# A change to a kernel

A Trainium2 kernel in Tile for eight cores. Each change is traced through the code before it is run; then its result is given, and at the end why.

## The inputs

From the reference program:

~~~python
D_MODEL = 1024
BATCH = 1
SEQ = 256
DEPTH = 2
EPS = 1e-6
MIX_DIM = D_MODEL
CONV_DIM = MIX_DIM // 2
CONV_GROUPS = 8
CONV_K = 3
LSTM_HEADS = 4
LSTM_DIM = MIX_DIM - CONV_DIM
LSTM_DH = LSTM_DIM // LSTM_HEADS
CHUNK = 128
OFF_XIN = 0
OFF_B = OFF_XIN + CONV_DIM
OFF_C = OFF_B + CONV_DIM
OFF_Q = OFF_C + CONV_DIM
OFF_K = OFF_Q + LSTM_DIM
OFF_V = OFF_K + LSTM_DIM
OFF_O = OFF_V + LSTM_DIM
OFF_IF = OFF_O + LSTM_DIM
IN_COLS = OFF_IF + 2 * LSTM_HEADS
N_MEM = 256
X_HEADS = 4
X_DH = D_MODEL // X_HEADS
P_HEADS = 8
N_KEYS = 128
N_EXPERTS = N_KEYS * N_KEYS
P_QDIM = 256
P_HALF = P_QDIM // 2
TOPK = 16
PEER_BLOCK = 128
kernel_name = 'hybrid_conv_mlstm_peer_block'
_drawn_inputs = setup_float32
def setup_float32(seed: int = 0) -> dict:
    key = jax.random.key(0)
    ks = jax.random.split(key, 24)
    def nrm(k, shape, scale):
        return jax.random.normal(k, shape, jnp.float32) * scale
    x = nrm(ks[0], (BATCH, SEQ, D_MODEL), 1.0)
    mem = nrm(ks[1], (BATCH, N_MEM, D_MODEL), 1.0)
    g_mix = 1.0 + nrm(ks[2], (DEPTH, D_MODEL), 0.02)
    w_in = nrm(ks[3], (DEPTH, D_MODEL, IN_COLS), D_MODEL ** -0.5)
    b_i = nrm(ks[4], (DEPTH, LSTM_HEADS), 0.1)
    b_f = 3.0 + nrm(ks[5], (DEPTH, LSTM_HEADS), 0.1)
    b_if = jnp.concatenate([b_i, b_f], axis=-1)
    conv_w = nrm(ks[6], (DEPTH, CONV_K, CONV_DIM), CONV_K ** -0.5)
    conv_b = nrm(ks[7], (DEPTH, CONV_DIM), 0.02)
    g_head = 1.0 + nrm(ks[8], (DEPTH, LSTM_DIM), 0.02)
    w_out = nrm(ks[9], (DEPTH, MIX_DIM, D_MODEL), MIX_DIM ** -0.5)
    g_xattn = 1.0 + nrm(ks[10], (DEPTH, D_MODEL), 0.02)
    g_mem = 1.0 + nrm(ks[11], (DEPTH, D_MODEL), 0.02)
    w_xq = nrm(ks[12], (DEPTH, D_MODEL, D_MODEL), D_MODEL ** -0.5)
    w_xk = nrm(ks[13], (DEPTH, D_MODEL, D_MODEL), D_MODEL ** -0.5)
    w_xv = nrm(ks[14], (DEPTH, D_MODEL, D_MODEL), D_MODEL ** -0.5)
    w_xo = nrm(ks[15], (DEPTH, D_MODEL, D_MODEL), D_MODEL ** -0.5)
    g_ffn = 1.0 + nrm(ks[16], (DEPTH, D_MODEL), 0.02)
    w_pq = nrm(ks[17], (DEPTH, D_MODEL, P_HEADS * P_QDIM), D_MODEL ** -0.5)
    sub_keys = nrm(ks[18], (DEPTH, P_HEADS, 2, N_KEYS, P_HALF), P_HALF ** -0.5)
    u_experts = nrm(ks[19], (DEPTH, N_EXPERTS, D_MODEL), D_MODEL ** -0.5)
    v_experts = nrm(ks[20], (DEPTH, N_EXPERTS, D_MODEL), 0.25)
    g_final = 1.0 + nrm(ks[21], (D_MODEL,), 0.02)
    return {'x': x, 'mem': mem, 'g_mix': g_mix, 'w_in': w_in, 'b_if': b_if, 'conv_w': conv_w,
            'conv_b': conv_b, 'g_head': g_head, 'w_out': w_out, 'g_xattn': g_xattn, 'g_mem': g_mem,
            'w_xq': w_xq, 'w_xk': w_xk, 'w_xv': w_xv, 'w_xo': w_xo, 'g_ffn': g_ffn, 'w_pq': w_pq,
            'sub_keys': sub_keys, 'u_experts': u_experts, 'v_experts': v_experts, 'g_final': g_final}
def setup_float32(seed=0):
    import zlib
    import numpy as np
    out = dict(_drawn_inputs(seed))
    spreads = {}
    factors = {'g_xattn': 7.31, 'g_mem': 5.779, 'g_final': 7.542, 'g_ffn': 3.146}
    for name, (base, spread) in spreads.items():
        noise = np.random.default_rng([zlib.crc32(name.encode()), seed]).standard_normal(out[name].shape)
        drawn = base * np.exp(spread * noise) if base else spread * noise
        out[name] = __import__('jax').numpy.asarray(drawn.astype(out[name].dtype))
    for name, factor in factors.items():
        out[name] = (out[name] * factor).astype(out[name].dtype)
    return out
def setup_inputs():
    return {k: jnp.asarray(v).astype(jnp.bfloat16) for k, v in setup_float32(0).items()}
~~~

## The kernel

This version passes the check below. Parts that the changes do not touch are left out, as marked.

~~~python
import concourse.bass as bass
import concourse.tile as tile
from concourse import mybir
ALL = ("core_a", "core_b", "hbm")
PAIR = ("core_a", "core_b")
BF = mybir.dt.bfloat16
F32 = mybir.dt.float32
HF = mybir.dt.float16
U32 = mybir.dt.uint32
I32 = mybir.dt.int32
OP = mybir.AluOpType
AF = mybir.ActivationFunctionType
AX = mybir.AxisListType
GROUPS = [list(range(8))]
EPS = 1e-6
T = 256
BLOCKS = [(0, 0, 1, 16), (16, 1, 1, 8), (24, 2, 2, 5), (34, 4, 4, 3), (46, 8, 8, 1)]
def input_shard_spec():
    return {
        "g_xattn": (None, ALL),
        "g_ffn": (None, ALL),
        "g_final": (ALL,),
# ... lines 23 to 35 left out
def kernel(tc, ins, outs):
    nc = tc.nc
    out = outs[0]
    V, S, P, PE, SP = nc.vector, nc.scalar, nc.gpsimd, nc.tensor, nc.sync
# ... lines 40 to 49 left out
    ):
        def ps(nm="ps"):
            return pp.tile([128, 512], F32, name=nm, tag="ps")
        def psf(nm="psf"):
            return pfl.tile([128, 512], F32, name=nm, tag="fill")
        def ptilef(nm="trf"):
            return pfl.tile([128, 1024], BF, name=nm, tag="fill")
        fillers = []
        NU = 10
        NV = 7
        def fill(ns):
            while ns > 0 and fillers:
                try:
                    ns -= next(fillers[0])
                except StopIteration:
                    fillers.pop(0)
            if ns > 0:
                warm(ns)
        def finish(gen):
            while gen in fillers:
                fill(100)
        def warm(ns):
            pw = psf("warm")
            for _ in range(max(1, int(ns) // 480)):
                PE.matmul(pw[:], lhsT=ones_bf[:], rhs=wide[:], start=True, stop=True)
        bulk = []
        hold = []
        def load(out, in_, depth=3):
            d = SP.dma_start(out=out, in_=in_)
            if hold:
                tc.add_manual_dep(d.ins, hold.pop().ins.name, mybir.DependencyInfo(mybir.DependencyClass.Sync, mybir.DependencyReason.DATA), reason="load after the exchange")
            if len(bulk) >= 3:
                tc.add_manual_dep(d.ins, bulk[-depth].ins.name, mybir.DependencyInfo(mybir.DependencyClass.Sync, mybir.DependencyReason.DATA), reason="load pacing")
            bulk.append(d)
            return d
        def ptile(nm="tr", dt=BF):
            return pt.tile([128, 1024], dt, name=nm, tag="tr")
# ... lines 87 to 90 left out
        par = pid_pe % 2
        half = bass.ds(par * 128, 128)
        mhalf = bass.ds(128 - par * 128, 256)
        x_full = ap.tile([128, 2, 1024], BF, name="x_full", tag="gat", bufs=2)
        S.dma_start(out=x_full[:, 0, :], in_=ins["x"][0, 0:128, :])
        P.dma_start(out=x_full[:, 1, :], in_=ins["x"][0, 128:256, :])
        g0 = cp.tile([8, 128], BF, name="g0")
        S.dma_start(out=g0[:], in_=ins["g_mix"][0:1, :].rearrange("o (k d) -> (o k) d", d=128))
        x_sb = cp.tile([128, 2, 128], BF, name="x_sb")
        gvec = cp.tile([32, 128], BF, name="gvec")
        V.memset(gvec[:], 0.0)
        S.dma_start(out=gvec[2:4, :], in_=ins["g_xattn"][:, :])
        S.dma_start(out=gvec[4:6, :], in_=ins["g_ffn"][:, :])
        gfin = cp.tile([1, 128], BF, name="gfin")
        gfb = cp.tile([128, 128], BF, name="gfb")
        vecs = cp.tile([64, 128], BF, name="vecs")
        V.memset(vecs[:], 0.0)
        bif_row = cp.tile([1, 2, 2], BF, name="bif_row")
        def load_vecs():
            own = bass.ds(pid * 128, 128)
            SP.dma_start(out=gvec[1:2, :], in_=ins["g_mix"][1:2, own])
            SP.dma_start(out=bif_row[0:1], in_=ins["b_if"][:, :].rearrange("l (q h) -> l q h", h=4)[:, :, bass.ds(head, 1)].rearrange("l q o -> o l q"))
            SP.dma_start(out=gfin[:], in_=ins["g_final"][:].rearrange("(a d) -> a d", a=1))
            SP.dma_start(out=x_sb[:], in_=ins["x"][0][:, own].rearrange("(a p) d -> p a d", p=128))
            SP.dma_start(out=vecs[7:9, :], in_=ins["g_head"][:, :])
            SP.dma_start(out=vecs[9:15, 0:64], in_=ins["conv_w"][:, :, :].rearrange("l k c -> (l k) c"))
            SP.dma_start(out=vecs[15:17, 0:64], in_=ins["conv_b"][:, :])
            SP.dma_start(out=vecs[17:33, :], in_=ins["g_mem"][:, :].rearrange("l (k d) -> (l k) d", d=128))
        def load_kxn(pool, nm, src, n, eng, tag=None):
            t = pool.tile([128, 8, n], BF, name=nm, tag=tag or nm)
            step = 8 if n < 256 else 4
            for k in range(0, 8, step):
                load(t[:, k : k + step, :], src[k * 128 : k * 128 + step * 128, :].rearrange("(k p) n -> p k n", p=128))
            return t
        def load_win(l):
            t = wp.tile([128, 8, 712], BF, name=f"win{l}", tag="win")
            win[l] = t
            w = ins["w_in"][l]
            groups = [
                [(448, 128, head * 128 + 2560), (576, 8, 3584)],
                [(192, 128, head * 128 + 1536), (320, 128, head * 128 + 2048)],
                [(584, 128, head * 128 + 3072)],
                [(0, 64, pid * 64), (64, 64, pid * 64 + 1024), (128, 64, pid * 64 + 512)],
            ]
            for g in groups:
                for o, n, c in g:
                    load(t[:, :, o : o + n], w[:, (bass.ds(c, n) if n == 128 or n == 64 else slice(c, c + n))].rearrange("(k p) n -> p k n", p=128))
                yield
        def load_wo(l):
            t = wp.tile([128, 4, 128], BF, name=f"wout{l}", tag="wout")
            load(t[:], ins["w_out"][l, 512:1024, :].rearrange("(k p) n -> p k n", p=128))
            return t
        win = [None, None]
        def load_mid(l, stg):
            w = {}
            w["wk"] = load_kxn(stg, f"wk{l}", ins["w_xk"][l], 256, SP)
            w["wv"] = load_kxn(stg, f"wv{l}", ins["w_xv"][l], 256, SP)
            yield w
            w["wq"] = load_kxn(wp, f"wq{l}", ins["w_xq"][l], 256, SP, tag="wq")
            w["wxo"] = load_kxn(wp, f"wxo{l}", ins["w_xo"][l], 128, SP, tag="wxo")
            yield w
            w["wpq"] = load_kxn(stg, f"wpq{l}", ins["w_pq"][l], 256, SP)
            w["keys"] = stg.tile([128, 2, 128], BF, name=f"keys{l}")
            load(w["keys"][:], ins["sub_keys"][l, 0].rearrange("p k c -> k p c"))
            yield w
        LNEXP = "natural_log_exp_and_others"
        S.preload_act_table_set(LNEXP)
        ident = cp.tile([128, 128], BF, name="ident")
        V.memset(ident[:], 0.0)
        P.affine_select(out=ident[:], in_=ident[:], compare_op=OP.not_equal, fill=1.0, base=0, pattern=[[-1, 128]], channel_multiplier=1)
        ident16 = cp.tile([128, 128], HF, name="ident16")
        V.tensor_copy(ident16[:], ident[:])
        identf = cp.tile([128, 128], F32, name="identf")
        V.tensor_copy(identf[:], ident[:])
        onesf = cp.tile([128, 128], F32, name="onesf")
        V.memset(onesf[:], 1.0)
        tri = cp.tile([128, 128], F32, name="tri")
        P.affine_select(out=tri[:], in_=onesf[:], compare_op=OP.is_ge, fill=0.0, base=0, pattern=[[1, 128]], channel_multiplier=-1)
        cmask = cp.tile([128, 384], BF, name="cmask")
        V.memset(cmask[:, 0:256], 0.0)
        V.memset(cmask[:, 256:384], -1e30)
        P.affine_select(out=cmask[:, 128:256], in_=cmask[:, 128:256], compare_op=OP.is_ge, fill=-1e30, base=0, pattern=[[1, 128]], channel_multiplier=-1)
        ones_bf = cp.tile([128, 128], BF, name="ones_bf")
        V.memset(ones_bf[:], 1.0)
        wide = cp.tile([128, 512], BF, name="wide")
        V.memset(wide[:], 1.0)
        iota_i = cp.tile([128, 256], I32, name="iota_i")
        P.iota(iota_i[:], pattern=[[1, 256]], base=0, channel_multiplier=0)
        iota_bf = cp.tile([128, 128], HF, name="iota_bf")
        V.tensor_copy(iota_bf[:], iota_i[:, 0:128])
        cols = cp.tile([128, 64], F32, name="cols")
        gcols = cp.tile([128, 8], F32, name="gcols")
        bif = cp.tile([128, 2, 2], F32, name="bif")
        taps = cp.tile([64, 6, 64], BF, name="taps")
        def make_cols():
            trv = ptile("trv")
            PE.transpose(trv[:, 0:64], vecs[:], ident[0:64, 0:64])
            PE.transpose(trv[:, 64:96], gvec[:], ident[0:32, 0:32])
            V.tensor_copy(cols[:], trv[:, 0:64])
            V.tensor_copy(gcols[:, 1:6], trv[:, 65:70])
            ps0 = ps("psbif")
            PE.matmul(ps0[:, 0:4], lhsT=ones_bf[0:1, :], rhs=bif_row[:].rearrange("p l q -> p (l q)"), start=True, stop=True)
            V.tensor_copy(bif[:].rearrange("p l q -> p (l q)"), ps0[:, 0:4])
        def make_taps():
            for i in range(6):
                V.tensor_scalar(taps[:, i, :], ident[0:64, 0:64], cols[0:64, 9 + i : 10 + i], None, OP.mult)
        iota8 = cp.tile([128, 128, 8], HF, name="iota8")
        code = cp.tile([128, 54], U32, name="code")
        def make_iotas():
            V.tensor_copy(iota8[:], iota_i[:, 0:128, None].broadcast_to([128, 128, 8]))
            code_i = iota_i[:].rearrange("p (i j) -> p i j", i=16)
            for o, i0, ni, nj in BLOCKS:
                V.tensor_copy(code[:, o : o + ni * nj].rearrange("p (i j) -> p i j", i=ni), code_i[:, i0 : i0 + ni, 0:nj].bitcast(U32))
        turn = [0]
        def broadcast(*items):
            turn[0] += 1
            with tc.collective(replica_groups=GROUPS, shared_outs=[i[0] for i in items], sems=len(items), stream=turn[0] % 4) as cc:
                incs = [cc.remote_dma_broadcast_einops(dst, src, remote_sem=sem, **{kind: pat}) for sem, (dst, src, kind, pat) in zip(cc.sems, items)]
                for sem, inc, item in zip(cc.sems, incs, items):
                    cc.wait_inc(sem, inc, acquire=[item[0]])
        nonef = cp.tile([1, 1], F32, name="nonef")
        V.memset(nonef[:], -1.0)
        epsc = cp.tile([128, 1], F32, name="epsc")
        V.memset(epsc[:], EPS)
        def rsqrt(dst, src, scale):
            S.activation(dst, src, AF.Ln, bias=epsc[:], scale=scale)
            S.activation(dst, dst, AF.Exp, scale=-0.5)
        def norm_gather(xT, gcol, nm, lo=False, own=False):
            items, parts = [], []
            def spread(nm, make):
                dst = ap.tile([128, 8, 128 if own else T], HF, name=nm, tag="xgT", bufs=2)
                src = ap.tile([128, 4, T], HF, name=nm[:2] + "o", tag="gat", bufs=2) if own else sp.tile([128, 1, T], HF, name=nm[:2])
                make(src[:, 0])
                if own:
                    V.tensor_copy(src[:, 1:4], src[:, 0:1].broadcast_to([128, 3, T]))
                    items.append((dst[:], src[:].rearrange("p g (h t) -> p (g h) t", h=2), "rearrange", "R p S f -> S p R f"))
                else:
                    items.append((dst[:], src[:, 0], "repeat", "R p f -> S p R f"))
                parts.append(dst)
                return src[:, 0]
            xg = spread(f"xgT_{nm}", lambda d: V.tensor_scalar(d, xT, gcol, None, OP.mult))
            if lo:
                spread(f"xlT_{nm}", lambda d: V.scalar_tensor_tensor(d, xT, gcol, xg, OP.mult, OP.subtract))
            item, part = sumsq(xT)
            items.append(item)
            broadcast(*items)
            return parts, part
        def sumsq(xT):
            sq = sp.tile([128, T], HF, name="sq")
            S.activation(sq[:], xT, AF.Square)
            p1 = ps("p1")
            PE.matmul(p1[0:1, 0:T], lhsT=ones_bf[:, 0:1], rhs=sq[:], start=True, stop=True)
            row = sp.tile([1, 2, T], BF, name="ssrow")
            S.copy(row[:, 0], p1[0:1, 0:T])
            V.tensor_tensor(row[:, 1], p1[0:1, 0:T], row[:, 0], OP.subtract)
            part = sp.tile([8, 2, T], BF, name="sspart")
            return (part[:].rearrange("p h t -> p (h t)"), row[:].rearrange("p h t -> p (h t)"), "repeat", "R p f -> S (R p) f"), part
        def rstd_of(part, bc=True, halves=(0, 1), own=False):
            p2 = ps("p2")
            n = len(halves)
            rs = sp.tile([128, T + 130], F32, name="rs")
# ... lines 252 to 264 left out
            if not own:
                rsqrt(rs[:, 2 : 2 + T], p3[:, 0:T], 1.0 / 1024)
                return rs[:, 2 : 2 + T], rs[:, 0:n]
            e = T + 128
            return rs[:, 2 : 2 + T], rs[:, 0:n], rs[:, 2 + T : 2 + e], lambda: rsqrt(rs[:, 2 : 2 + e], p3[:, 0:e], 1.0 / 1024)
        def proj(dst, w, lo, n, parts, start=True, stop=True):
            for h, xp in enumerate(parts):
                for k in range(8):
                    PE.matmul(dst, lhsT=w[:, k, lo : lo + n], rhs=xp[:, k, :], start=(start and h == 0 and k == 0), stop=(stop and h == len(parts) - 1 and k == 7))
        def proj_t(dst, w, lo, n, parts, a):
            for h, xp in enumerate(parts):
                for k in range(8):
                    PE.matmul(dst, lhsT=xp[:, k, a * 128 : a * 128 + 128], rhs=w[:, k, lo : lo + n], start=(h == 0 and k == 0), stop=(h == len(parts) - 1 and k == 7))
        rsm = cp.tile([128, 2], F32, name="rsm")
        memT = cp.tile([128, 8, T], BF, name="memT")
        rsmb = cp.tile([128, T], F32, name="rsmb")
        def load_mem(mem_sb):
            for a in range(2):
                load(mem_sb[:, a, :], ins["mem"][0, a * 128 : a * 128 + 128, :])
        scaled = [None, None]
        def scale_mem(l, stg=None):
            mg = wp.tile([128, 8, T], HF, name=f"mg{l}", tag="gs", bufs=2)
            ml = wp.tile([128, 8, T], HF, name=f"ml{l}", tag="gs", bufs=2)
            scaled[l] = mg, ml
            for k in range(8):
                gm = cols[:, 17 + 8 * l + k : 18 + 8 * l + k]
                if l == 0:
                    P.tensor_scalar(mg[:, k, :], memT[:, k, :], gm, None, OP.mult)
                    mf = stg.tile([128, T], F32, name="mf", bufs=2)
                    P.tensor_scalar(mf[:], memT[:, k, :], gm, None, OP.mult)
                    P.tensor_tensor(ml[:, k, :], mf[:], mg[:, k, :], OP.subtract)
                else:
                    S.activation(mg[:, k, :], memT[:, k, :], AF.Copy, scale=gm)
                    V.scalar_tensor_tensor(ml[:, k, :], memT[:, k, :], gm, mg[:, k, :], OP.mult, OP.subtract)
        def prep_gen(l, w, dst, stg, ug, lead):
            mg, ml = scaled[l]
            kT = wp.tile([128, 2, 2, T], HF, name=f"kT{l}", tag="kT")
            kf = stg.tile([128, 2, T], F32, name="kf", tag="wT", bufs=2)
            for b in range(2):
                pk = psf("pk")
                for h, xp in enumerate([mg, ml]):
                    for k in range(8):
                        PE.matmul(pk[:, 0:T], lhsT=w["wk"][:, k, b * 128 : b * 128 + 128], rhs=xp[:, k, :], start=(h == 0 and k == 0), stop=(h == 1 and k == 7))
                    yield 1050
                V.tensor_tensor(kf[:, b], pk[:, 0:T], rsmb[:], OP.mult)
# ... lines 310 to 312 left out
            vh = wp.tile([128, 2, 256], HF, name=f"vh{l}", tag="vh")
            for a in range(2):
                pv = psf("pv")
                proj_t(pv[:, 0:256], w["wv"], 0, 256, [mg], a)
                yield 1050
                S.activation(vh[:, a, :], pv[:, 0:256], AF.Copy, scale=rsm[:, a : a + 1])
# ... lines 319 to 321 left out
            kyT = stg.tile([128, 2, 128], BF, name="kyT")
            wTs = []
            for p in range(2):
# ... lines 325 to 327 left out
                wT = stg.tile([128, 1024], BF, name="wT", tag="wT", bufs=2)
# ... lines 329 to 340 left out
            wr = wp.tile([128, 8, 256], HF, name=f"wr{l}", tag="wr")
# ... lines 342 to 360 left out
        def load_u(l, i):
            uns.append(usp.tile([128, 1024], BF, name="un"))
            load(uns[-1][:], ins["u_experts"][l, i * 128 : i * 128 + 128, :], 3 - l)
        def u_gen(l, uT, vt):
            def load_v(j):
                load(vt[:, j, :], ins["v_experts"][l, j * 128 : j * 128 + 128, :], 3 - l)
            for j in range(NV):
                load_v(j)
            for i in range(16):
# ... lines 370 to 374 left out
                un = uns.pop(0)
                tru = ptilef("tru")
                for k in range(8):
                    PE.transpose(tru[:, k * 128 : k * 128 + 128], un[:, k * 128 : k * 128 + 128], ident[:])
                yield 540
                for h in range(2):
                    dst = uT[:, 4 * h : 4 * h + 4, i * 128 : i * 128 + 128]
                    src = tru[:, 512 * h : 512 * h + 512].rearrange("p (k e) -> p k e", k=4)
                    if h == 0 and evac_dve[0]:
                        V.tensor_copy(dst, src)
                    else:
                        S.copy(dst, src)
                udone[l] = i + 1
        def first_norm(w, stg, mem_sb):
            hi = ap.tile([128, 8, T], HF, name="xgT_mix0", tag="xgT", bufs=2)
            lo = ap.tile([128, 8, T], HF, name="xlT_mix0", tag="xgT", bufs=2)
            trg = ptile("trg")
            PE.transpose(trg[:, 0:8], g0[:], ident[0:8, 0:8])
            g0c = cp.tile([128, 8], F32, name="g0c")
            V.tensor_copy(g0c[:], trg[:, 0:8])
            xts = []
            for kg in range(2):
                t = ptilef("trx")
                for kk in range(4):
                    for a in range(2):
                        k = 4 * kg + kk
                        PE.transpose(t[:, kk * 256 + a * 128 : kk * 256 + a * 128 + 128], x_full[:, a, k * 128 : k * 128 + 128], ident[:])
                xts.append(t)
            for k in range(8):
                src = xts[k // 4][:, (k % 4) * 256 : (k % 4) * 256 + 256]
                S.activation(hi[:, k, :], src, AF.Copy, scale=g0c[:, k : k + 1])
                V.scalar_tensor_tensor(lo[:, k, :], src, g0c[:, k : k + 1], hi[:, k, :], OP.mult, OP.subtract)
            pvs = [ps("pvg"), psf("pvg1")]
            warm(1000)
            for h, xp in enumerate((hi, lo)):
                for a in range(2):
                    for k in range(8):
                        PE.matmul(pvs[a][:, 0:136], lhsT=xp[:, k, a * 128 : a * 128 + 128], rhs=w[:, k, 448:584], start=(h == 0 and k == 0), stop=(h == 1 and k == 7))
                if h == 0:
                    for a in range(2):
                        trm = ptilef("trm") if a == 0 else ptile("trm1")
                        for k in range(8):
                            PE.transpose(trm[:, k * 128 : k * 128 + 128], mem_sb[:, a, k * 128 : k * 128 + 128], ident[:])
                        V.tensor_copy(memT[:, :, a * 128 : a * 128 + 128], trm[:].rearrange("p (k t) -> p k t", k=8))
            junk = stg.tile([128, 1024], BF, name="junk", tag="wT", bufs=2)
            ssx = cp.tile([128, 2], F32, name="ssx")
            for a in range(2):
                S.activation(junk[:], x_full[:, a, :], AF.Square, accum_out=ssx[:, a : a + 1])
            rs = sp.tile([128, T + 130], F32, name="rs")
            rsqrt(rs[:, 0:2], ssx[:], 1.0 / 1024)
            make_cols()
            scale_mem(0, stg)
            rdiag = stg.tile([128, 256], F32, name="rdiag")
            def wide_rstd():
                for a in range(2):
                    V.tensor_scalar(rdiag[:, a * 128 : a * 128 + 128], identf[:], rs[:, a : a + 1], None, OP.mult)
                p3 = ps("p3")
                for a in range(2):
                    PE.matmul(p3[:, a * 128 : a * 128 + 128], lhsT=onesf[:], rhs=rdiag[:, a * 128 : a * 128 + 128], start=True, stop=True)
                PE.matmul(p3[:, 256:384], lhsT=onesf[:], rhs=rdiag[:, half], start=True, stop=True)
                V.tensor_copy(rs[:, 2:386], p3[:, 0:384])
            def mem_norm():
                ssm = cp.tile([128, 2], F32, name="ssm")
                junk = stg.tile([128, 1024], BF, name="junk", tag="wT", bufs=2)
                for a in range(2):
                    S.activation(junk[:], mem_sb[:, a, :], AF.Square, accum_out=ssm[:, a : a + 1])
                rsqrt(rsm[:], ssm[:], 1.0 / 1024)
                rdm = stg.tile([128, 2, 128], F32, name="rdm")
                pm = psf("pm")
                for a in range(2):
                    V.tensor_scalar(rdm[:, a, :], identf[:], rsm[:, a : a + 1], None, OP.mult)
                    PE.matmul(pm[:, a * 128 : a * 128 + 128], lhsT=onesf[:], rhs=rdm[:, a, :], start=True, stop=True)
                V.tensor_copy(rsmb[:], pm[:, 0:256])
            def residual():
                trx = ptile("trx0")
                for a in range(2):
                    PE.transpose(trx[:, a * 128 : a * 128 + 128], x_sb[:, a, :], ident[:])
                x0 = sp.tile([128, T], F32, name="xT", bufs=2)
                V.tensor_copy(x0[:], trx[:, 0:256])
                return x0[:]
            return (hi, lo), pvs, (rs[:, 2 : 2 + T], rs[:, 0:2], rs[:, 2 + T : 130 + T]), wide_rstd, mem_norm, residual
        def mixer(l, xT, stg, mem_sb):
            w = win[l]
            evac_dve[0] = True
            if l == 0:
                xgT, pvs, (rstd, rcol, rown), wide_rstd, mem_norm, residual = first_norm(w, stg, mem_sb)
                pva = [(pvs[0], 0), (pvs[1], 0)]
            else:
                xgT, part = norm_gather(xT, gcols[:, l : l + 1], f"mix{l}")
                fill(2100)
                pv = ps("pvg")
                pva = [(pv, 0), (pv, 256)]
                for a in range(2):
                    proj_t(pv[:, a * 256 : a * 256 + 136], w, 448, 136, xgT, a)
                rstd, rcol, rown, wide_rstd = rstd_of(part, own=True)
            gt = sp.tile([128, 2, 2], F32, name="gt")
            for a, (pv, o) in enumerate(pva):
                V.scalar_tensor_tensor(gt[:, :, a], pv[:, bass.ds(o + 128 + head_v, 2, step=4)], rcol[:, a : a + 1], bif[:, l, :], OP.mult, OP.add)
            nf = sp.tile([128, 2], F32, name="nf")
            V.tensor_scalar(nf[:], gt[:, 1, :], -1.0, 80.0, OP.mult, OP.min)
            lf = sp.tile([128, 2], F32, name="lf")
            S.activation(lf[:], nf[:], AF.Exp)
            S.activation(lf[:], lf[:], AF.Ln, bias=1.0)
            if l == 1:
                wide_rstd()
            ni = sp.tile([128, 2], F32, name="ni")
            V.tensor_scalar(ni[:], gt[:, 0, :], -1.0, None, OP.mult)
            lsf = sp.tile([128, 2], F32, name="lsf")
            V.scalar_tensor_tensor(lsf[:], lf[:], -1.0, gt[:, 1, :], OP.mult, OP.min)
            pqk = ps("pqk")
            own = [xp[:, :, half] for xp in xgT]
            proj(pqk[:, 0:128], w, 192, 128, own)
            if l == 0:
                wide_rstd()
            proj(pqk[:, 256:512], w, 320, 128, xgT)
            qT = sp.tile([128, 128], HF, name="qT")
            V.scalar_tensor_tensor(qT[:], pqk[:, 0:128], 128.0 ** -0.5, rown, OP.mult, OP.mult)
            kT = sp.tile([128, T], HF, name="kTm")
            V.tensor_tensor(kT[:], pqk[:, 256:512], rstd, OP.mult)
            vv = sp.tile([128, 2, 128], HF, name="vv")
            for a, (pv, o) in enumerate(pva):
                V.tensor_scalar(vv[:, a, :], pv[:, o : o + 128], rcol[:, a : a + 1], None, OP.mult)
            pr = ps("prow")
            for a in range(2):
                r = pr[0:1, a * 128 : a * 128 + 128]
                PE.matmul(r, lhsT=ni[:, a : a + 1], rhs=identf[:], start=True, stop=False)
                if a == 1:
                    PE.matmul(r, lhsT=lsf[:, 0:1], rhs=onesf[:], start=False, stop=False)
                PE.matmul(r, lhsT=lsf[:, a : a + 1], rhs=tri[:], start=False, stop=True)
            prb = ps("prb")
            PE.matmul(prb[0:1, 0:128], lhsT=lsf[:, 0:1], rhs=tri[:], start=True, stop=True)
            PE.matmul(prb[0:1, 128:256], lhsT=lsf[:, 0:1], rhs=onesf[:], start=True, stop=False)
            PE.matmul(prb[0:1, 128:256], lhsT=lsf[:, 1:2], rhs=tri[:], start=False, stop=True)
            nmrow = sp.tile([1, 256], F32, name="mrow")
            V.tensor_tensor_scan(nmrow[:], pr[0:1, 0:256], wide[0:1, 0:256], 0.0, OP.min, OP.mult)
            crow = sp.tile([1, 256], F32, name="crow")
            S.copy(crow[:], pr[0:1, 0:256])
            erow = sp.tile([1, 256], F32, name="nb")
            V.tensor_tensor(erow[:], nmrow[:], prb[0:1, 0:256], OP.subtract)
            V.tensor_scalar(erow[:], erow[:], 42.0, None, OP.min)
            if l == 0:
                mem_norm()
                xT = residual()
            po = ps("po")
            proj(po[:, 0:128], w, 584, 128, own)
            pss = ps("pss")
            for a in range(2):
                PE.matmul(pss[:, a * 128 : a * 128 + 128], lhsT=kT[:, a * 128 : a * 128 + 128], rhs=qT[:], start=True, stop=True)
            for a in range(2):
                PE.matmul(pss[:, 384 + a : 385 + a], lhsT=crow[:, a * 128 : a * 128 + 128], rhs=nonef[:], start=True, stop=True)
            ccol = sp.tile([128, 2], F32, name="ccol")
            S.copy(ccol[:], pss[:, 384:386])
            pd = ps("pd")
            PE.matmul(pd[:, 0:256], lhsT=ident[:], rhs=cmask[:, mhalf], start=True, stop=False)
            PE.matmul(pd[:, 0:256], lhsT=onesf[0:1, :], rhs=nmrow[:, None, half].broadcast_to([1, 2, 128]), start=False, stop=True)
            dw = sp.tile([128, 256], F32, name="dw")
            for a in range(2):
                S.activation(dw[:, a * 128 : a * 128 + 128], pd[:, a * 128 : a * 128 + 128], AF.Exp, bias=ccol[:, a : a + 1])
            pe_ = ps("pen")
            PE.matmul(pe_[:, 0:128], lhsT=onesf[0:1, :], rhs=erow[:, half], start=True, stop=True)
            en = sp.tile([128, 128], F32, name="en")
            S.activation(en[:], pe_[:, 0:128], AF.Exp)
            zo = sp.tile([128, 128], F32, name="zo")
            V.tensor_tensor(zo[:], po[:, 0:128], rown, OP.mult)
            V.tensor_scalar(zo[:], zo[:], -42.0, None, OP.max)
            S.activation(zo[:], zo[:], AF.Exp, scale=-1.0)
            if l == 0:
                make_taps()
# ... lines 543 to 545 left out
            sd = sp.tile([128, 256], HF, name="sd")
# ... lines 547 to 552 left out
            dd = sp.tile([128, 128], F32, name="dd")
# ... lines 554 to 561 left out
            u1 = sp.tile([64, T], F32, name="u1")
            u2 = sp.tile([64, T], F32, name="u2")
            u = sp.tile([64, T + 2], HF, name="u")
            bg = sp.tile([64, T], F32, name="bg", tag="u2")
            pcc = ps("pcc")
            yc = sp.tile([64, T], HF, name="yc")
            def conv_in():
                V.tensor_tensor(u1[:], pcv[0:64, 0:256], rstd[0:64], OP.mult)
                V.tensor_tensor(u2[:], pcv[64:128, 0:256], rstd[64:128], OP.mult)
                V.memset(u[:, 0:2], 0.0)
                V.tensor_tensor(u[:, 2 : T + 2], u1[:], u2[:], OP.mult)
            def conv_out():
                for k in range(3):
                    PE.matmul(pcc[0:64, 0:256], lhsT=taps[:, 3 * l + k, :], rhs=u[:, k : k + T], start=(k == 0), stop=(k == 2))
                V.tensor_tensor(bg[:], pcb[0:64, 0:256], rstd[0:64], OP.mult)
                V.scalar_tensor_tensor(yc[:], pcc[0:64, 0:256], cols[0:64, 15 + l : 16 + l], bg[:], OP.add, OP.mult)
            if l == 1:
                conv_in()
            hl = sp.tile([128, 128], F32, name="hl", tag="en")
            V.tensor_tensor(hl[:], pn[:, 0:128], dd[:], OP.mult)
            hsq = sp.tile([128, 128], HF, name="hsq")
            S.activation(hsq[:], hl[:], AF.Square)
            if l == 1:
                fill(1050)
                conv_out()
            else:
                conv_in()
            ph = ps("ph")
            PE.matmul(ph[:, 0:128], lhsT=ones_bf[:], rhs=hsq[:], start=True, stop=True)
            hr = sp.tile([128, 128], F32, name="hr", tag="zo")
            rsqrt(hr[:], ph[:, 0:128], 1.0 / 128)
            if nx == 2:
                proj(pcb[0:64, 0:256], w, 128, 64, xgT[1:], start=False)
            else:
                fill(1000)
            yl = sp.tile([128, 128], HF, name="yl")
            V.scalar_tensor_tensor(yl[:], hl[:], cols[:, 7 + l : 8 + l], hr[:], OP.mult, OP.mult)
            ycT = ap.tile([64, 8, T], HF, name=f"ycT{l}", tag="gat", bufs=2)
            ylT = ap.tile([128, 8, 128], HF, name=f"ylT{l}", tag="gat", bufs=2)
            if l == 0:
                conv_out()
                make_iotas()
            items = [(ycT[:], yc[:], "repeat", "R p f -> S p R f"), (ylT[:], yl[:], "repeat", "R p f -> S p R f")]
            broadcast(*(items[::-1] if l == 0 else items))
            fill(2600)
            pf = ps("pf")
            wo = mid[l]["wo"]
            woc = mid[l]["woc"]
# ... lines 610 to 613 left out
            xn = sp.tile([128, T], F32, name="xT", bufs=2)
            V.tensor_tensor(xn[:], pf[:, 0:256], xT, OP.add)
            return xn[:]
        def xattn(l, xT):
            (xgT, xlT), part = norm_gather(xT, gcols[:, 2 + l : 3 + l], f"xa{l}", lo=True, own=True)
            fill(3200 if l == 0 else 2160)
            wq = mid[l]["wq"]
            pq = ps("xq")
            for b in range(2):
                for h, xp in enumerate((xgT, xlT)):
                    for k in range(8):
                        PE.matmul(pq[:, b * 128 : b * 128 + 128], lhsT=wq[:, k, b * 128 : b * 128 + 128], rhs=xp[:, k, :], start=(h == 0 and k == 0), stop=(h == 1 and k == 7))
            qh = sp.tile([128, 2, 2, 128], HF, name="qh", tag="qTk")
            S.copy(qh[:, 0].rearrange("p b t -> p (b t)"), pq[:, 0:256])
# ... lines 628 to 639 left out
            r16 = sp.tile([128, 1], F32, name="r16")
            V.tensor_scalar(r16[:], rc, 1.0 / 16, None, OP.mult)
            mx = sp.tile([128, 1], F32, name="mx")
            V.reduce_max(mx[:], pss[:, 0:256], axis=AX.X)
            V.scalar_tensor_tensor(mx[:], mx[:], -1.0, r16[:], OP.mult, OP.mult)
            pr = sp.tile([128, 256], F32, name="pr", tag="dw")
            z = sp.tile([128, 1], F32, name="z")
            S.activation(pr[:], pss[:, 0:256], AF.Exp, bias=mx[:], scale=r16[:], accum_out=z[:])
            V.reciprocal(z[:], z[:])
            pb = sp.tile([128, 256], HF, name="pb")
# ... lines 650 to 654 left out
            pT = sp.tile([128, 2, 128], HF, name="pT", tag="yl")
# ... lines 656 to 662 left out
            oT = sp.tile([128, 256], HF, name="oT", tag="qT")
            V.tensor_copy(oT[:], pov[:, 0:256])
            oTa = ap.tile([128, 8, 2, 128], HF, name=f"oTa{l}", tag="gat", bufs=2)
# ... lines 666 to 672 left out
            xn = sp.tile([128, T], F32, name="xT", bufs=2)
            V.tensor_tensor(xn[:], pf[:, 0:256], xT, OP.add)
            return xn[:]
        def route(gp, l, a, pk, rcol, sc, sc2, dst):
# ... lines 677 to 679 left out
            sv = gp.tile([128, 2, 16], F32, name="sv", bufs=2)
# ... lines 681 to 689 left out
            cand = gp.tile([128, 54], F32, name="cand", bufs=2)
# ... lines 691 to 693 left out
            si_u = gp.tile([128, 2, 16], U32, name="si_u", bufs=2)
# ... lines 695 to 698 left out
            si = gp.tile([128, 2, 16], HF, name="si", bufs=2)
            V.tensor_copy(si[:], si_u[:])
            yield
            wv = gp.tile([128, 16], F32, name="wv", bufs=2)
            cnd2 = gp.tile([128, 54], F32, name="cnd2", bufs=2)
            V.max(wv[:, 0:8], cand[:])
            yield
            nmx = gp.tile([128, 1], F32, name="nmx", bufs=2)
# ... lines 707 to 712 left out
            ge = gp.tile([128, 16], F32, name="ge", bufs=2)
            gz = gp.tile([128, 1], F32, name="gz", bufs=2)
            S.activation(ge[:], wv[:], AF.Exp, bias=nmx[:], scale=rcol[:, a : a + 1], accum_out=gz[:])
            rk_u = gp.tile([128, 2, 16], U32, name="rk_u", bufs=2)
# ... lines 717 to 720 left out
            rk = gp.tile([128, 2, 16], HF, name="rk", bufs=2)
            V.tensor_copy(rk[:], rk_u[:])
            yield
            e = gp.tile([128, 2, 16, 16], HF, name="eq", bufs=1)
# ... lines 725 to 729 left out
            r48 = gp.tile([128, 3, 16], HF, name="r48", bufs=2)
# ... lines 731 to 737 left out
        def send_routes(gp, r48):
            trr = ptile("trr", HF)
            for q in range(3):
                PE.transpose(trr[0:16, q * 128 : q * 128 + 128], r48[:, q, :], ident16[:])
            rT = gp.tile([16, 3, 128], HF, name="rT", bufs=2)
            V.tensor_copy(rT[:], trr[0:16, 0:384].rearrange("p (q t) -> p q t", q=3))
            prs = gp.tile([128, 3, 16], HF, name="prs", bufs=2)
            broadcast((prs[:], rT[:], "rearrange", "R m q (S t) -> S (R m) q t"))
            return prs
        def one_hots(gp, prs, c):
            at = gp.tile([128, 128, 8], HF, name="at", tag="at", bufs=3)
            bt = gp.tile([128, 128, 8], HF, name="bt", tag="bt", bufs=3)
            q = prs[:, :, None, 8 * c : 8 * c + 8]
            first = V.tensor_tensor(at[:], iota8[:], q[:, 0].broadcast_to([128, 128, 8]), OP.is_equal)
            V.tensor_tensor(bt[:], iota8[:], q[:, 1].broadcast_to([128, 128, 8]), OP.is_equal)
            V.tensor_tensor(at[:], at[:], q[:, 2].broadcast_to([128, 128, 8]), OP.mult)
            return at, bt, first
        def gates(gs, ab, c):
            at, bt, _ = ab
            for t4 in range(2):
                pg = ps("pg")
                for tt in range(4):
                    t = 4 * t4 + tt
                    PE.matmul(pg[:, tt * 128 : tt * 128 + 128], lhsT=bt[:, :, t], rhs=at[:, :, t], start=True, stop=True)
                o = 8 * c + 4 * t4
                S.copy(gs[:, :, :, o : o + 4].rearrange("p s i t -> p t (s i)"), pg[:].rearrange("p (t i) -> p t i", t=4))
        def peer(l, xT, gp):
# ... lines 765 to 776 left out
            hT = gp.tile([128, 8, T], HF, name="hT", tag="gr", bufs=2)
            for k in range(0, 8, 2):
                P.tensor_tensor(hT[:, k : k + 2, :], xgT[:, k : k + 2, :], rstd[:, None, :].broadcast_to([128, 2, T]), OP.mult)
            wa = gp.tile([128, 16, T], HF, name="wa")
            RAW = 2
            pas = [None] * 8
            def act_mm(i2):
# ... lines 784 to 792 left out
                if i2 < RAW:
                    an = gp.tile([128, 2, T], F32, name="an", tag="at", bufs=3)
# ... lines 795 to 797 left out
            def pull(n):
                for _ in range(n):
                    if udone[l] < 16:
                        fill(1)
            evac_dve[0] = False
            def gelu(i2):
                S.activation(wa[:, 2 * i2 : 2 * i2 + 2, :].rearrange("p i t -> p (i t)"), pas[i2], AF.Gelu)
            sc = gp.tile([128, 4, 128], F32, name="sc")
            sc2 = gp.tile([128, 2, 2, 128], F32, name="sc2")
# ... lines 807 to 832 left out
            gss = [wp.tile([128, 8, 16, 16], HF, name="gs", tag="gs", bufs=2) for _ in range(2)]
            grs = [gp.tile([128, 8, 16, 16], HF, name="gr", tag="gr", bufs=2) for _ in range(2)]
            def send_gates(a):
                broadcast((grs[a][:].rearrange("p r i t -> p r (i t)"), gss[a][:].rearrange("p s i t -> p s (i t)"), "rearrange", "R p S f -> S p R f"))
# ... lines 837 to 865 left out
            for a in range(2):
                od = gp.tile([128, 1024], HF, name="od", tag="at", bufs=3)
# ... lines 868 to 875 left out
                orv = gp.tile([128, 8, 128], HF, name="orv", tag="bt", bufs=3)
# ... lines 877 to 896 left out
            xn = sp.tile([128, T], F32, name="xT", bufs=2)
            V.tensor_tensor(xn[:], pz[:, 0:256], xT, OP.add)
            return xn[:]
        def load_woc(l):
            t = wp.tile([64, 8, 128], BF, name=f"woc{l}", tag="woc")
            load(t[:], ins["w_out"][l, 0:512, :].rearrange("(k p) n -> p k n", p=64))
            return t
        def load_out(l):
            return dict(wo=load_wo(l), woc=load_woc(l))
        def until(dst, key):
            while key not in dst:
                fill(100)
        def new_experts(l):
            return ep.tile([128, 8, 2048], BF, name=f"uT{l}", tag="uT"), ep.tile([128, 16, 1024], BF, name=f"vt{l}", tag="vt")
        xT = None
        ENG = {mybir.EngineType.PE, mybir.EngineType.Activation, mybir.EngineType.DVE}
        mid, prep, experts = [None, None], [{}, {}], [None, None]
        for l in range(2):
            with tc.sbuf_pool(name=f"stage{l}", bufs=1, reuse_waits="tile") as stg:
                mem_sb = None
                if l == 0:
                    mem_sb = stg.tile([128, 2, 1024], BF, name="mem_sb")
                    wgen = load_win(0)
                    next(wgen)
                    load_vecs()
                    load_mem(mem_sb)
                    for _ in wgen:
                        pass
                mgen = load_mid(l, stg)
                midw = next(mgen)
                if l == 0:
# ... lines 928 to 937 left out
                ug = u_gen(l, *experts[l])
                fillers.append(prep_gen(l, midw, prep[l], stg, ug, 5 if l == 0 else 0))
                with tc.manual_schedule(engines=ENG):
                    if l == 0:
                        warm(2400)
                    xT = mixer(l, xT, stg, mem_sb)
                    xT = xattn(l, xT)
# ... lines 945 to 956 left out
        fo = sp.tile([128, 2, 128], HF, name="fo", tag="sd")
        V.tensor_tensor(fo[:], xT[:, 0:256].rearrange("p (a d) -> p a d", a=2), gfb[:, None].broadcast_to([128, 2, 128]), OP.mult)
        ss = sp.tile([128, 2], F32, name="ss", tag="lf")
        sq = sp.tile([128, T], HF, name="sq")
        for a in range(2):
            S.activation(sq[:, a * 128 : a * 128 + 128], xT[:, a * 128 : a * 128 + 128], AF.Square, accum_out=ss[:, a : a + 1])
        fa = ap.tile([128, 8, 256], HF, name="fa", tag="gat", bufs=2)
        ssa = sp.tile([128, 8, 2], F32, name="ssa", tag="dw")
        broadcast((ssa[:], ss[:], "repeat", "R p f -> S p R f"), (fa[:], fo[:].rearrange("p a d -> p (a d)"), "repeat", "R p f -> S p R f"))
        rcol = sp.tile([128, 2], F32, name="rcol", tag="nf")
        V.tensor_reduce(rcol[:], ssa[:].rearrange("p r a -> p a r"), axis=AX.X, op=OP.add)
        rsqrt(rcol[:], rcol[:], 1.0 / 1024)
        yo = ap.tile([128, 2, 8, 128], BF, name="yo", tag="xgT", bufs=2)
# ... lines 970 to 973 left out
~~~

## The check

Each version is built for the chip and then run in the instruction-level simulator with its race detector on. The run must end, and the outputs must be finite and agree with the reference within bounds. A version can fail by a data race, a semaphore race, a deadlock, NaN or inf, wrong values, a read of memory that it has not written, or a refusal by the build. The simulator fills memory that was never written with NaN and refuses most reads of bytes that still belong to an earlier tile. Tile gives a tile its slot at its first write; tiles of one tag take their slots in the order in which the code first writes them, while other ready work may be reordered; a deadlock over slots is found when the kernel is built. The race detector takes semaphore waits and drains, with what follows from them, as order. Queue order serves between TensorE's matmuls and transposes, except in the row-tile case below; on another engine it does not order a compute instruction's write after an earlier compute instruction's read, whatever the distance. It also counts as data races, when nothing orders them, two engines on one PSUM bank and 32-partition quadrant, reads included; two matmuls from different row tiles of one tiling mode into one bank and quadrant; and two Pool instructions in which different Q7 cores both read or both write the same 16 partitions, the cores being counted from each operand's start partition. A wait on an engine's compute instruction covers its earlier compute instructions. Most reads of SBUF or PSUM bytes last written under another tensor's name are refused, padding included.

## Change 1, to the kernel above

~~~diff
--- before.py
+++ after.py
@@ -78,7 +78,7 @@
             d = SP.dma_start(out=out, in_=in_)
             if hold:
                 tc.add_manual_dep(d.ins, hold.pop().ins.name, mybir.DependencyInfo(mybir.DependencyClass.Sync, mybir.DependencyReason.DATA), reason="load after the exchange")
-            if len(bulk) >= 3:
+            if len(bulk) >= depth:
                 tc.add_manual_dep(d.ins, bulk[-depth].ins.name, mybir.DependencyInfo(mybir.DependencyClass.Sync, mybir.DependencyReason.DATA), reason="load pacing")
             bulk.append(d)
             return d
@@ -122,7 +122,7 @@
             for k in range(0, 8, step):
                 load(t[:, k : k + step, :], src[k * 128 : k * 128 + step * 128, :].rearrange("(k p) n -> p k n", p=128))
             return t
-        def load_win(l):
+        def load_win(l, depth=3):
             t = wp.tile([128, 8, 712], BF, name=f"win{l}", tag="win")
             win[l] = t
             w = ins["w_in"][l]
@@ -134,7 +134,7 @@
             ]
             for g in groups:
                 for o, n, c in g:
-                    load(t[:, :, o : o + n], w[:, (bass.ds(c, n) if n == 128 or n == 64 else slice(c, c + n))].rearrange("(k p) n -> p k n", p=128))
+                    load(t[:, :, o : o + n], w[:, (bass.ds(c, n) if n == 128 or n == 64 else slice(c, c + n))].rearrange("(k p) n -> p k n", p=128), depth)
                 yield
         def load_wo(l):
             t = wp.tile([128, 4, 128], BF, name=f"wout{l}", tag="wout")
@@ -280,7 +280,7 @@
         rsmb = cp.tile([128, T], F32, name="rsmb")
         def load_mem(mem_sb):
             for a in range(2):
-                load(mem_sb[:, a, :], ins["mem"][0, a * 128 : a * 128 + 128, :])
+                load(mem_sb[:, a, :], ins["mem"][0, a * 128 : a * 128 + 128, :], 99)
         scaled = [None, None]
         def scale_mem(l, stg=None):
             mg = wp.tile([128, 8, T], HF, name=f"mg{l}", tag="gs", bufs=2)
@@ -289,9 +289,9 @@
             for k in range(8):
                 gm = cols[:, 17 + 8 * l + k : 18 + 8 * l + k]
                 if l == 0:
-                    P.tensor_scalar(mg[:, k, :], memT[:, k, :], gm, None, OP.mult)
+                    S.activation(mg[:, k, :], memT[:, k, :], AF.Copy, scale=gm)
                     mf = stg.tile([128, T], F32, name="mf", bufs=2)
-                    P.tensor_scalar(mf[:], memT[:, k, :], gm, None, OP.mult)
+                    P.tensor_tensor(mf[:], memT[:, k, :], gm.broadcast_to([128, T]), OP.mult)
                     P.tensor_tensor(ml[:, k, :], mf[:], mg[:, k, :], OP.subtract)
                 else:
                     S.activation(mg[:, k, :], memT[:, k, :], AF.Copy, scale=gm)
@@ -393,51 +393,51 @@
             g0c = cp.tile([128, 8], F32, name="g0c")
             V.tensor_copy(g0c[:], trg[:, 0:8])
             xts = []
-            for kg in range(2):
-                t = ptilef("trx")
-                for kk in range(4):
+            for j in range(4):
+                t = pp.tile([128, 1024], BF, name="trx", tag="ps") if j % 2 == 0 else ptilef("trx")
+                for kk in range(2):
                     for a in range(2):
-                        k = 4 * kg + kk
+                        k = 2 * j + kk
                         PE.transpose(t[:, kk * 256 + a * 128 : kk * 256 + a * 128 + 128], x_full[:, a, k * 128 : k * 128 + 128], ident[:])
                 xts.append(t)
-            for k in range(8):
-                src = xts[k // 4][:, (k % 4) * 256 : (k % 4) * 256 + 256]
+            junk = stg.tile([128, 1024], BF, name="junk", tag="wT", bufs=2)
+            ssx = cp.tile([128, 2], F32, name="ssx")
+            ssm = cp.tile([128, 2], F32, name="ssm")
+            S.activation(junk[:], x_full[:, 0, :], AF.Square, accum_out=ssx[:, 0:1])
+            order = [0, 2, 4, 6, 1, 3, 5, 7]
+            for k in order:
+                src = xts[k // 2][:, (k % 2) * 256 : (k % 2) * 256 + 256]
                 S.activation(hi[:, k, :], src, AF.Copy, scale=g0c[:, k : k + 1])
                 V.scalar_tensor_tensor(lo[:, k, :], src, g0c[:, k : k + 1], hi[:, k, :], OP.mult, OP.subtract)
-            pvs = [ps("pvg"), psf("pvg1")]
-            warm(1000)
-            for h, xp in enumerate((hi, lo)):
-                for a in range(2):
-                    for k in range(8):
-                        PE.matmul(pvs[a][:, 0:136], lhsT=xp[:, k, a * 128 : a * 128 + 128], rhs=w[:, k, 448:584], start=(h == 0 and k == 0), stop=(h == 1 and k == 7))
-                if h == 0:
-                    for a in range(2):
-                        trm = ptilef("trm") if a == 0 else ptile("trm1")
-                        for k in range(8):
-                            PE.transpose(trm[:, k * 128 : k * 128 + 128], mem_sb[:, a, k * 128 : k * 128 + 128], ident[:])
-                        V.tensor_copy(memT[:, :, a * 128 : a * 128 + 128], trm[:].rearrange("p (k t) -> p k t", k=8))
-            junk = stg.tile([128, 1024], BF, name="junk", tag="wT", bufs=2)
-            ssx = cp.tile([128, 2], F32, name="ssx")
-            for a in range(2):
-                S.activation(junk[:], x_full[:, a, :], AF.Square, accum_out=ssx[:, a : a + 1])
+            S.activation(junk[:], x_full[:, 1, :], AF.Square, accum_out=ssx[:, 1:2])
             rs = sp.tile([128, T + 130], F32, name="rs")
             rsqrt(rs[:, 0:2], ssx[:], 1.0 / 1024)
+            pvs = [ps("pvg"), ps("pvg1")]
+            trms = [ptilef("trm"), ptilef("trm1")]
+            warm(500)
+            for i, k in enumerate(order):
+                for h, xp in enumerate((hi, lo)):
+                    for a in range(2):
+                        PE.matmul(pvs[a][:, 0:136], lhsT=xp[:, k, a * 128 : a * 128 + 128], rhs=w[:, k, 448:584], start=(h == 0 and i == 0), stop=(h == 1 and i == 7))
+                if i == 5 or i == 6:
+                    for kk in range(8):
+                        PE.transpose(trms[i - 5][:, kk * 128 : kk * 128 + 128], mem_sb[:, i - 5, kk * 128 : kk * 128 + 128], ident[:])
             make_cols()
-            scale_mem(0, stg)
+            def mem_t():
+                for a in range(2):
+                    V.tensor_copy(memT[:, :, a * 128 : a * 128 + 128], trms[a][:].rearrange("p (k t) -> p k t", k=8))
+                    S.activation(junk[:], mem_sb[:, a, :], AF.Square, accum_out=ssm[:, a : a + 1])
+                scale_mem(0, stg)
             rdiag = stg.tile([128, 256], F32, name="rdiag")
             def wide_rstd():
                 for a in range(2):
-                    V.tensor_scalar(rdiag[:, a * 128 : a * 128 + 128], identf[:], rs[:, a : a + 1], None, OP.mult)
+                    P.tensor_scalar(rdiag[:, a * 128 : a * 128 + 128], identf[:], rs[:, a : a + 1], None, OP.mult)
                 p3 = ps("p3")
                 for a in range(2):
                     PE.matmul(p3[:, a * 128 : a * 128 + 128], lhsT=onesf[:], rhs=rdiag[:, a * 128 : a * 128 + 128], start=True, stop=True)
                 PE.matmul(p3[:, 256:384], lhsT=onesf[:], rhs=rdiag[:, half], start=True, stop=True)
                 V.tensor_copy(rs[:, 2:386], p3[:, 0:384])
             def mem_norm():
-                ssm = cp.tile([128, 2], F32, name="ssm")
-                junk = stg.tile([128, 1024], BF, name="junk", tag="wT", bufs=2)
-                for a in range(2):
-                    S.activation(junk[:], mem_sb[:, a, :], AF.Square, accum_out=ssm[:, a : a + 1])
                 rsqrt(rsm[:], ssm[:], 1.0 / 1024)
                 rdm = stg.tile([128, 2, 128], F32, name="rdm")
                 pm = psf("pm")
@@ -452,12 +452,12 @@
                 x0 = sp.tile([128, T], F32, name="xT", bufs=2)
                 V.tensor_copy(x0[:], trx[:, 0:256])
                 return x0[:]
-            return (hi, lo), pvs, (rs[:, 2 : 2 + T], rs[:, 0:2], rs[:, 2 + T : 130 + T]), wide_rstd, mem_norm, residual
+            return (hi, lo), pvs, (rs[:, 2 : 2 + T], rs[:, 0:2], rs[:, 2 + T : 130 + T]), wide_rstd, mem_t, mem_norm, residual
         def mixer(l, xT, stg, mem_sb):
             w = win[l]
             evac_dve[0] = True
             if l == 0:
-                xgT, pvs, (rstd, rcol, rown), wide_rstd, mem_norm, residual = first_norm(w, stg, mem_sb)
+                xgT, pvs, (rstd, rcol, rown), wide_rstd, mem_t, mem_norm, residual = first_norm(w, stg, mem_sb)
                 pva = [(pvs[0], 0), (pvs[1], 0)]
             else:
                 xgT, part = norm_gather(xT, gcols[:, l : l + 1], f"mix{l}")
@@ -486,6 +486,7 @@
             proj(pqk[:, 0:128], w, 192, 128, own)
             if l == 0:
                 wide_rstd()
+                mem_t()
             proj(pqk[:, 256:512], w, 320, 128, xgT)
             qT = sp.tile([128, 128], HF, name="qT")
             V.scalar_tensor_tensor(qT[:], pqk[:, 0:128], 128.0 ** -0.5, rown, OP.mult, OP.mult)
@@ -512,9 +513,6 @@
             erow = sp.tile([1, 256], F32, name="nb")
             V.tensor_tensor(erow[:], nmrow[:], prb[0:1, 0:256], OP.subtract)
             V.tensor_scalar(erow[:], erow[:], 42.0, None, OP.min)
-            if l == 0:
-                mem_norm()
-                xT = residual()
             po = ps("po")
             proj(po[:, 0:128], w, 584, 128, own)
             pss = ps("pss")
@@ -600,9 +598,12 @@
             ylT = ap.tile([128, 8, 128], HF, name=f"ylT{l}", tag="gat", bufs=2)
             if l == 0:
                 conv_out()
-                make_iotas()
             items = [(ycT[:], yc[:], "repeat", "R p f -> S p R f"), (ylT[:], yl[:], "repeat", "R p f -> S p R f")]
             broadcast(*(items[::-1] if l == 0 else items))
+            if l == 0:
+                mem_norm()
+                xT = residual()
+                make_iotas()
             fill(2600)
             pf = ps("pf")
             wo = mid[l]["wo"]
@@ -916,7 +917,7 @@
                 mem_sb = None
                 if l == 0:
                     mem_sb = stg.tile([128, 2, 1024], BF, name="mem_sb")
-                    wgen = load_win(0)
+                    wgen = load_win(0, 99)
                     next(wgen)
                     load_vecs()
                     load_mem(mem_sb)
~~~

### Trace

1. The diff, hunk by hunk.
 - `load`: guard `len(bulk) >= 3` becomes `>= depth`; touches the pacing edges on `bulk[-depth]`.
 - `load_win(l, depth=3)`: passes depth to `load`; the first call uses 99.
 - `load_mem`: depth 99.
 - `scale_mem`, l == 0: `mg` moves from Pool to ScalarE; `mf` becomes a Pool `tensor_tensor` with `gm.broadcast_to([128, T])`.
 - `first_norm`: four `trx` tiles, two from `pp` tag "ps" and two from `pfl` tag "fill"; `junk`, `ssx`, `ssm` allocated early; the k order is permuted; `pvs` both from "ps"; two `trm` tiles from "fill"; the transposes go inside the matmul loop; the memT copies move into `mem_t`.
 - `wide_rstd`: `rdiag` made on Pool.
 - `mem_norm`: squares removed, since `mem_t` now makes them.
 - `mixer`: `mem_t()` follows `wide_rstd()`; `mem_norm`, `residual`, `make_iotas` follow the broadcast.

2. Pacing. Can `bulk[-depth]` go out of range? The guard is now `len(bulk) >= depth`, so index -99 needs 99 entries. Other callers use 3 or `3 - l`, which is 3 or 2. With depth 2 and len 2, `bulk[-2]` exists. The removed pacing edges guard no data: the destinations are written once each, and tile dependencies remain. This closes on `if len(bulk) >= depth:`.

3. Win columns with depth 99. The first group writes 448..583, then `load_vecs`, `load_mem`, then the other groups. Matmuls read `w[:, k, 448:584]` under the same tile. More DMAs are in flight, but Tile gives them semaphores. Closed.

4. `scale_mem` operands. `S.activation(mg[:, k, :], memT[:, k, :], AF.Copy, scale=gm)` is the form of the l == 1 branch: gm is `cols[:, 17+k : 18+k]`, F32 [128,1], in SBUF. `P.tensor_tensor(mf[:], memT[:, k, :], gm.broadcast_to([128, T]), OP.mult)` has BF and F32 inputs, F32 output, all SBUF. GpSimd has no PSUM route, but none is used. A broadcast of a [128,1] slice along the free axis is a step of 0, as in `gfb[:, None].broadcast_to`. The partition start is 0 for all operands, so each Q7 core keeps its 16 partitions. Then `P.tensor_tensor(ml, mf, mg, subtract)` reads mg from ScalarE, a cross-engine dependency that Tile follows. `cols` is written by `make_cols()` before `mem_t()`. Legal.

5. Pool writes to `mf`, bufs=2, eight tiles: trip k reuses the slot of k-2. The earlier reader is Pool's own `ml` subtract of k-2. Is write after read on Pool ordered? The release of the tile gives the wait, and mf's reuse had the same shape with a Pool writer and reader; the new instruction changes neither producer engine nor consumer. The `ml` of k also waits on ScalarE. Partition split is identical at each instruction.

6. PSUM slots of `trx`. Trips: j=0 "ps", j=1 "fill", j=2 "ps", j=3 "fill". A [128,1024] BF tile takes 2048 bytes, one bank, equal to [128,512] F32, so the slot sizes hold. How many slots has each pool? The `pp` and `pfl` lines are left out. The old code held two "fill" tiles at once (`xts`), after which `psf("pvg1")` reused the tag; so "fill" has at least two slots unless the pool would block the writes: both `trx` were written in PE order before the readers. With one slot, the second `trx` write would wait for the first's readers, which are ScalarE and VectorE instructions independent of PE, so that does not deadlock either.

7. "fill" sequence in the order of the `tile()` calls: `warm(2400)`, trx1, trx3, then `trm`, `trm1`, `warm(500)`. Slot order is by first write, not by `tile()`. `warm(500)` writes its tile first, then trm at i == 5, trm1 at i == 6. trm and trm1 stay live until `mem_t` copies them. Does anything between require "fill"? Between the loop and `mem_t()`: `make_cols` uses `ptile` (tag "tr") and `ps`; `gt` etc. use none; `pqk` uses `ps`; `wide_rstd` uses `ps("p3")`. No `fill()` call lies between, as the next `fill` in the mixer for l == 0 comes after the copies. If "fill" has two slots, warm, trm and trm1 wait for the releases of the `trx` tiles and of warm, which need only the ScalarE and VectorE readers of `trx` and PE matmuls. Closed by the `V.tensor_copy(memT...)` in `mem_t`, which depends on no later "fill" tile.

8. "ps" sequence. trx0, trx2, pvg, pvg1, psbif, pqk, p3. Live: pvg and pvg1 are held until `vv` reads them, after `pqk`. trx0 and trx2 are freed when their ScalarE and VectorE readers end, before the loop's matmuls need the last. Previously only pvg was in "ps". Peak: pvg, pvg1, pqk, p3, with psbif freed early. Then `vv` follows kT, before `prow`. At pqk's readers `qT` needs `rown`, written from p3 by `V.tensor_copy(rs[:, 2:386], p3[:, 0:384])`. So four slots must coexist: pvg, pvg1, pqk, p3. Old: pvg, pqk, p3. Elsewhere in the printed l == 1 code, after `pqk`, `prow` is read by `crow` and the scan, `prb` by `erow`, `po` until `zo`, `pss`, `pd`, `pen`: po is live through pss, pd and pen since `zo` is after `en` in VectorE order. pss is read later by `sd`, whose lines are left out, and pd is read by `dw` before. So po, pss, pen coexist, with pd freed. `pcv` and `pcb`, whose lines are left out, and `pcc`, `pn` and `ph` come later, not all at once: pcv is held until `conv_in`, pcb until `conv_out`, pn until `hl`. For l == 0, pcb is held through `ph` to `conv_out`, whose pcc is written after ph. The printed lines do not fix the slot count; the chip has 8 banks over "ps", "fill" and "tr". If "ps" had three, p3 would wait on pvg, whose reader `vv` comes after `kT`, which needs p3: a cycle.

9. Can the three-slot case be excluded? Banks: "fill" probably two, "tr" at least one. `ps` of `act_mm` and `pas` are left out. In the l == 1 mixer, pqk, pvg and p3 coexist, with p2 needed just before. In `rstd_of`, p2 and p3 with pvg precede pqk. With two "fill" and two "tr" at most, four remain for "ps". So four is plausible though not shown.

10. `pvg` accumulation. Each bank holds one group: `start=(h == 0 and i == 0)`, `stop=(h == 1 and i == 7)`. Two different banks, a alternating, so neither first_mm clears the other's bits. Transposes in between write other banks. The order list touches all of 0..7 once. `xts[k // 2][:, (k % 2) * 256 ...]` agrees with k = 2*j + kk: k=5 is tile 2, column 256. Closed.

11. Engine order on the manual schedule. ScalarE: hi for k=0 (tile 0, "ps"), 2 (tile 1), 4, 6, then odds. VectorE reads the same bank as ScalarE: `lo` reads `src` while ScalarE may read the next k's bank. Consecutive k in order use different tiles, so `hi` k=2 on tile 1 may overlap `lo` k=0 on tile 0; Tile's bank tracking orders any same-tile pair anyway. Closed.

12. `junk`: tag "wT", bufs=2, one tile now rather than two. Writers are all ScalarE squares: x_full 0, x_full 1, mem 0, mem 1. Nothing reads it. `prep_gen`'s `kf` and `wT` share the tag; kf's first write is inside a later `fill`, after `mem_t`'s last junk write. Allocation order junk, then kf, and the last junk accessor, a ScalarE square in `mem_t`, precedes them in the code. No cycle.

13. `rsm` and `rsmb` producers moved later. `mem_norm()` now precedes `fill(2600)`, the first filler step in the l == 0 mixer printed; `kf` reads rsmb and `vh` reads rsm in `prep_gen`. The conv section has `if l == 1: fill(1050)`, but `if nx == 2: ... else: fill(1000)` also exists; for l == 0 xgT has two parts, and lines with nx are left out, consistent with `nx == 2`. A filler in lines 543 to 561 cannot be seen. `pm = psf("pm")` is written before that fill. `xT` is set by `residual()` before `V.tensor_tensor(xn[:], pf[:, 0:256], xT, OP.add)`. Its tag "xT" has 2 slots. Closed on printed lines.

14. `wide_rstd` on Pool: `P.tensor_scalar(rdiag..., identf, rs[:, a:a+1])` reads SBUF F32; rs[:, 0:2] comes from `rsqrt`. `rs[:, 2:386]` is then written, disjoint columns. `make_iotas` moves after the broadcast; iota8 and code serve `peer` only. Closed.

15. Forecast. The riskiest new access is the second "ps" tile `pvg1` held across `p3`; it closes if "ps" has four slots, which the bank budget permits. The others close on `mem_t()` preceding `make_taps` and every printed filler, and `mem_norm()` preceding `fill(2600)`. The remaining fault, if any, is a slot deadlock. A pass is forecast.

Verdict before the run: it passes the check (chance of passing: 77 in 100).

### Result

The version passed the check.

## Why change 1 passed

A near version deadlocked:

~~~text
concourse.bass_interp.DeadlockException: Deadlock detected!
Tile xgT_xa0_675 (needed by I-692, InstRemoteDMABroadcastHostgenTriggerAnt from kernel.py::207) is waiting for a slot of tag 'xgT' of pool 'act' (bufs=2); all of that tag's slots are held by xgT_mix0_256, xlT_mix0_257.
Tile xlT_xa0_679 (needed by I-692, InstRemoteDMABroadcastHostgenTriggerAnt from kernel.py::207) is waiting for a slot of tag 'xgT' of pool 'act' (bufs=2); all of that tag's slots are held by xgT_mix0_256, xlT_mix0_257.
Tile trv_360 (needed by I-361, InstMatmult from kernel.py::187) is waiting for a slot of tag 'tr' of pool 'ptr' (bufs=1); all of that tag's slots are held by trm1_309.
[cut]
~~~

From that version to this one:

~~~diff
--- before.py
+++ after.py
@@ -414,5 +414,5 @@
             rsqrt(rs[:, 0:2], ssx[:], 1.0 / 1024)
             pvs = [ps("pvg"), ps("pvg1")]
-            trms = [ptilef("trm"), ptile("trm1")]
+            trms = [ptilef("trm"), ptilef("trm1")]
             warm(500)
             for i, k in enumerate(order):
~~~

The place where it could most easily have broken is the second memory transpose, because its reader was moved far down the program. `mem_t()` copies `trms[a]` into `memT` only after `wide_rstd()` in the mixer, so both `trm` tiles stay live across `make_cols()`, which writes `trv = ptile("trv")`.

The line that keeps it right is `trms = [ptilef("trm"), ptilef("trm1")]`. It puts both tiles in tag "fill". Between their writes and the copies in `mem_t()`, the printed code writes no other "fill" tile, and `trv` finds tag "tr" free.

The near version differs in that one line, with `ptile("trm1")`. Its message says tag 'tr' of pool 'ptr' has bufs=1, held by trm1_309, while trv_360 waits. The copy that would release `trm1` comes after work that needs `make_cols()`: VectorE's `gt` reads `bif`, which the later lines of `make_cols()` write, and in the manual schedule those precede the copy. So the slot waits on its own successor. The xgT lines of the message are likely a consequence, since xgT_mix0 and xlT_mix0 are not released while the mixer is stuck.

The deciding rule, that a tile waits for a slot of its tag, comes from the message and the code.

On a chip. No chip run of this version is shown, and a pass in the simulator leaves that open.

The trace in hindsight. The forecast was right. Step 7 decided it: it listed what stands between the loop and `mem_t()` and placed `make_cols` on tag "tr", away from `trm` and `trm1`. It did not name the one-slot "tr" as the danger, and step 15 ranked `pvg1` across `p3` as riskiest instead.

Step 6 is false: with one "fill" slot the second `trx` write of that tag (j=3) would deadlock. It would wait for the readers of j=1, which include k=3, and in `order` ScalarE reaches k=3 only after k=6, a reader of j=3. `trm1` would likewise wait for `trm`, whose copy in `mem_t()` follows `make_cols`, which PE issues after `trm1`'s transposes. The pass settles that "fill" offers enough slots.

Steps 8 and 9 guessed the "ps" count from left-out lines; the pass settles that it suffices. Step 8 is also false where it keeps `po` live through `pen` because `zo` is after `en` in VectorE order: `en` is a ScalarE activation, and the VectorE read of `po` does not wait for it. Step 9 is false where it makes `pqk` and `p3` coexist at l == 1: there `wide_rstd()` makes the last read of `p3`, before `pqk` in the code, and that read needs nothing from `pqk`. Step 13 rested on the left-out lines 543 to 561, and step 6 on the left-out pool lines. The message gives "tr" one slot, within step 9's range.

To carry over. When a change moves a PSUM tile's reader later, list every tile of the same tag first written between its writer and the moved reader, and check that the tag has enough slots for those that have to be live together.
